# A change to a kernel

A Trainium2 kernel in raw Bass. Each change is traced through the code before it is run; then its result is given, and at the end why.

## The inputs

From the reference program:

~~~python
D_MODEL = 1024
BATCH = 1
SEQ = 512
DEPTH = 2
CHUNK = 64
Q_BLOCK = 128
EPS = 1e-6
SSD_HEAD_DIM = 64
SSD_WIDTH = D_MODEL // 2
SSD_HEADS = SSD_WIDTH // SSD_HEAD_DIM
SSD_GROUPS = 2
SSD_STATE = 64
CONV_WIDTH = 4
XBC_WIDTH = SSD_WIDTH + 2 * SSD_GROUPS * SSD_STATE
POOL_WINDOWS = (2, 4, 8, 16)
POOL_GROUPS = len(POOL_WINDOWS)
POOL_WIDTH = D_MODEL // 4
POOL_GROUP_DIM = POOL_WIDTH // POOL_GROUPS
SB_HEAD_DIM = 64
SB_WIDTH = D_MODEL // 4
SB_HEADS = SB_WIDTH // SB_HEAD_DIM
MIX_WIDTH = SSD_WIDTH + POOL_WIDTH + SB_WIDTH
IN_WIDTH = SSD_WIDTH + XBC_WIDTH + SSD_HEADS + POOL_WIDTH + 3 * SB_WIDTH
PEER_HEADS = 8
PEER_TOPK = 16
N_KEYS = 128
N_EXPERTS = N_KEYS * N_KEYS
PEER_QDIM = 256
PEER_HALF = PEER_QDIM // 2
PEER_BLOCK = 128
kernel_name = "hybrid_ssd_pool_stickbreak_peer"
_drawn_inputs = setup_inputs
def setup_inputs(seed: int = 0):
    key = jax.random.key(seed)
    ks = jax.random.split(key, 22)
    L, D = DEPTH, D_MODEL
    f32 = jnp.float32
    nrm = jax.random.normal
    dt0 = jnp.exp(jax.random.uniform(ks[9], (L, SSD_HEADS), f32,
                                     float(np.log(1e-3)), float(np.log(1e-1))))
    return {
        'x': nrm(ks[0], (BATCH, SEQ, D), f32),
        'c': nrm(ks[1], (BATCH, D), f32),
        'ada_w': nrm(ks[2], (L, D, 6 * D), f32) * (0.5 * D ** -0.5),
        'ada_b': nrm(ks[3], (L, 6 * D), f32) * 0.01,
        'mix_norm_g': 1.0 + 0.05 * nrm(ks[4], (L, D), f32),
        'ffn_norm_g': 1.0 + 0.05 * nrm(ks[5], (L, D), f32),
        'w_in': nrm(ks[6], (L, D, IN_WIDTH), f32) * D ** -0.5,
        'conv_w': nrm(ks[7], (L, CONV_WIDTH, XBC_WIDTH), f32) * CONV_WIDTH ** -0.5,
        'conv_b': nrm(ks[8], (L, XBC_WIDTH), f32) * 0.01,
        'dt_bias': dt0 + jnp.log(-jnp.expm1(-dt0)),
        'a_log': jnp.log(jax.random.uniform(ks[10], (L, SSD_HEADS), f32, 1.0, 16.0)),
        'd_skip': 1.0 + 0.05 * nrm(ks[11], (L, SSD_HEADS), f32),
        'ssd_norm_g': 1.0 + 0.05 * nrm(ks[12], (L, SSD_WIDTH), f32),
        'pool_w': nrm(ks[13], (L, POOL_GROUPS, POOL_GROUP_DIM, POOL_GROUP_DIM), f32) * POOL_GROUP_DIM ** -0.5,
        'pool_scale': 1.0 + 0.1 * nrm(ks[14], (L, POOL_WIDTH), f32),
        'w_out': nrm(ks[15], (L, MIX_WIDTH, D), f32) * MIX_WIDTH ** -0.5,
        'peer_wq': nrm(ks[16], (L, D, PEER_HEADS * PEER_QDIM), f32) * D ** -0.5,
        'peer_keys': nrm(ks[17], (L, PEER_HEADS, 2, N_KEYS, PEER_HALF), f32) * PEER_HALF ** -0.5,
        'peer_u': nrm(ks[18], (L, N_EXPERTS, D), f32) * D ** -0.5,
        'peer_v': nrm(ks[19], (L, N_EXPERTS, D), f32),
        'final_norm_g': 1.0 + 0.05 * nrm(ks[20], (D,), f32),
    }
def setup_inputs(seed=0):
    import zlib
    import numpy as np
    out = dict(_drawn_inputs(seed))
    spreads = {}
    factors = {'conv_b': 3.489}
    for name, (base, spread) in spreads.items():
        noise = np.random.default_rng([zlib.crc32(name.encode()), seed]).standard_normal(out[name].shape)
        drawn = base * np.exp(spread * noise) if base else spread * noise
        out[name] = jnp.asarray(drawn.astype(out[name].dtype))
    for name, factor in factors.items():
        out[name] = (out[name] * factor).astype(out[name].dtype)
    return out
~~~

## The kernel

This version passes the check below. Parts that the changes do not touch are left out, as marked.

~~~python
from contextlib import ExitStack, contextmanager
import concourse.bass as bass
from concourse import mybir
F32 = mybir.dt.float32
F32R = mybir.dt.float32r
U32 = mybir.dt.uint32
ALU = mybir.AluOpType
ACT = mybir.ActivationFunctionType
AX = mybir.AxisListType
P = 128
LAYERS = 2
D = 1024
KT = D // P
T = 512
NT = T // P
EPS = 1e-6
HEADS = 8
HD = 64
SB_HEADS = 4
XS0, B0, C0, XP0, Z0, Q0, K0, V0 = 0, 4, 5, 6, 8, 12, 14, 16
N_IN = 18
DT_TILE = 8
LOOSE = XP0
N_OUT = KT
N_Q = 16
N_KEYS = 128
OUT0 = N_IN
WQ0 = OUT0 + N_OUT
U0 = WQ0 + N_Q
EV0 = U0 + N_KEYS
STREAM = EV0 + N_KEYS
TAKEN = EV0
assert EV0 % 2 == 0 and U0 % 2 == 0 and WQ0 % 2 == 0 and OUT0 % 2 == 0
PAD = 16
PJW = PAD + T
ADA_W = 6 * D * KT // N_KEYS
ADA_BLOCKS = 6 * D // ADA_W
ADA_ROWS = KT // 2
ADA_TERMS = ADA_BLOCKS * KT
assert ADA_BLOCKS == N_KEYS // 8 and ADA_TERMS == N_KEYS
SEGS = 16
PH = 8
TOPK = 16
HK = PH * TOPK
assert HK == P
GROUP = 4
GROUPS = N_KEYS // GROUP
GCHUNK = 64
GCHUNKS = T // GCHUNK
QUAD = 4
QUADS = T // QUAD
G_PICK = 3
G_GATE0 = NT * G_PICK
TILE_QUADS = 2
G_GATE = QUADS // (TILE_QUADS * GROUP)
G_REST0 = G_GATE0 + G_GATE
G_CHUNK = GCHUNK // (QUAD * TILE_QUADS * GROUP)
assert G_REST0 + 2 <= GROUPS
PARAMS = [("ada_b", 48), ("g_mix", KT), ("g_ffn", KT), ("conv_w", 24), ("conv_b", 6), ("ssd_g", 4),
          ("pool_scale", 2), ("d_skip", 4), ("dt_bias", HEADS), ("a_log", HEADS),
          ("w_dt", KT * HEADS), ("pool_w", 2 * P)]
PCOL = {}
_c = 0
for _n, _w in PARAMS:
    PCOL[_n] = (_c, _w)
    _c += _w
NPAR = _c
DVE_STEPS = 460
HI_PARTS = 2 * KT + 2
ACT_STEPS = 8
class Steps:
    def __init__(self, eng, sem, settled=None):
        self.eng, self.sem, self.settled, self.base, self.n = eng, sem, settled, 0, 0
    def settle(self):
        self.eng.sem_inc(self.settled, 1)
    def link(self, ins):
        ins.then_inc(self.sem, 1)
        self.n += 1
        self.eng.wait_ge(self.sem, self.base + self.n)
    @contextmanager
    def loop(self, i, times, per):
        base, n = self.base, self.n
        self.base, self.n = base + n + i * per, 0
        yield
        assert self.n == per, (self.n, per)
        self.base, self.n = base, n + times * per
def build(nc, xT, cT, final_g, adaw, wst, params, keysT, g_dram, a_dram, outT):
    ctx = ExitStack()
    with ctx:
        def sb(name, shape, dt=F32, where=ctx):
            return where.enter_context(nc.sbuf_tensor(name, shape, dt))
        def sem(name):
            return ctx.enter_context(nc.semaphore(name))
# ... lines 94 to 97 left out
        ones = sb("ones", [P, P])
# ... lines 99 to 104 left out
        mod = sb("mod", [P, 6, KT])
        gs = sb("gs", [P, 2, KT])
        hH = sb("hH", [P, KT, T], F32R)
        hL = sb("hL", [P, KT, T], F32R)
# ... lines 109 to 111 left out
        tiny = sb("tiny", [P, 16, 32])
        def pcol(name, n=None):
            a, w = PCOL[name]
            return par[:, a:a + w]
        mixer = ExitStack()
        pj = sb("pj", [P, N_IN, PJW], where=mixer)
        h32 = sb("h32", [P, KT, T], where=mixer)
        nrm = sb("nrm", [P, 4, T], where=mixer)
        W4 = [T - P * i for i in range(NT)]
        O4 = [sum(W4[:i]) for i in range(NT)]
        WA = sum(W4)
        scan = ExitStack()
        xbc = sb("xbc", [P, 6, T], where=scan)
        xdt = sb("xdt", [P, NT, T], where=scan)
        y_tok = sb("y_tok", [P, NT, T], where=scan)
# ... lines 127 to 143 left out
        pool_c = sb("pool_c", [P, 2, PJW], where=pools)
        pooled = sb("pooled", [P, 2, T], where=pools)
        pools.close()
        nlk = [sb(f"nlk{s}", [P, WA], where=mixer) for s in range(2)]
        arg = [sb(f"arg{s}", [P, WA], where=mixer) for s in range(2)]
        mixer.close()
        mixed = h32
        router = ExitStack()
# ... lines 152 to 191 left out
        ada_acc = sb("ada_acc", [P, 6 * D], where=late)
        late.close()
        bank = [ctx.enter_context(nc.psum_tensor(f"bank{i}", [P, T], F32)) for i in range(8)]
# ... lines 195 to 202 left out
        s_adam = sem("modulation_done")
# ... lines 204 to 216 left out
        s_rhs = sem("rhs_ready")
        s_dve = sem("dve_steps")
# ... lines 219 to 245 left out
        s_ygv = sem("y_gated")
        s_ysq = sem("y_squares_ready")
        s_yss = sem("y_square_sum_done")
        s_yvar = sem("y_variance_ready")
        s_ymix = sem("y_and_pool_mixed_ready")
        s_yroot = sem("y_root_ready")
# ... lines 252 to 255 left out
        s_vtv = sem("v_tokens_ready")
# ... lines 257 to 286 left out
        def _(sp):
# ... lines 288 to 290 left out
            def load_w(l, n, s):
                sp.dma_start(w_raw[:, s, :], wst[l, n]).then_inc(s_raw[s], 16)
            def next_w(l, n, s):
                sp.wait_ge(s_wh, l * STREAM + n + 1)
                sp.wait_ge(s_wl, l * STREAM + n + 1)
                load_w(l, n + 2, s)
            def store_act(l, p, s):
                sp.wait_ge(s_taken, l * TAKEN + p * 2 + (U0 + 4))
                sp.dma_start(a_dram[p], act_out[:, s, :, :]).then_inc(s_ast[s], 16)
            def load_group(l, g, h, s):
                for q in range(2):
                    sp.wait_ge(s_ast[q], (l * GROUPS + g + 2) * 16)
                sp.dma_start(act_in[s][:, :, :, :], a_dram[bass.ds(g * 2, 2)].rearrange("q p b t -> p q b t")
                             ).then_inc(s_ain[s], 16)
                sp.dma_start(gates[s][:, :, :, :],
                             g_dram[:, :, bass.ds(g * GROUP, GROUP), :].rearrange("c p b t -> p c b t")
                             ).then_inc(s_gin[s], 16)
            def load_ada(src, cb, half, slot):
                sp.dma_start(ada_buf[:, slot, :, :], adaw[src, cb * 2 + half]).then_inc(s_ada[slot], 16)
            for c in range(4):
# ... lines 311 to 315 left out
            with sp.Fori(0, LAYERS) as l:
# ... lines 317 to 323 left out
                with sp.Fori(0, N_OUT // 2) as i:
                    for s in range(2):
                        next_w(l, i * 2 + OUT0 + s, s)
                sp.wait_ge(s_rhs, l * 3 + 2)
                sp.dma_start(keys[:, :, :], keysT[l]).then_inc(s_keys, 16)
                with sp.Fori(0, N_Q // 2) as i:
                    for s in range(2):
                        next_w(l, i * 2 + WQ0 + s, s)
                def groups(first, times):
                    with sp.Fori(first, first + times) as g:
                        for s in range(2):
                            for j in range(2):
                                next_w(l, g * GROUP + (U0 + 2 + 2 * s + j), j)
                            store_act(l, g * 2 + s, s)
                next_w(l, U0, 0)
                next_w(l, U0 + 1, 1)
                groups(0, GROUPS - 2)
                for s in range(2):
                    sp.wait_ge(s_gst[s], (l * (GCHUNKS // 2) + GCHUNKS // 2) * 16)
                for s in range(2):
                    load_group(l, s, 0, s)
                    load_ada(l, 0, s, s)
                groups(GROUPS - 2, 1)
                for j in range(2):
                    next_w(l, (EV0 - 2) + j, j)
                store_act(l, N_KEYS // 2 - 2, 0)
# ... lines 350 to 364 left out
        def _(pool):
            pool.memset(ones[:, :], 1.0).then_inc(s_const, 1)
            pool.memset(ident[:, :], 0.0).then_inc(s_const, 1)
            pool.memset(tri_le[:, :], 1.0).then_inc(s_const, 1)
            pool.memset(tri_ge[:, :], 1.0).then_inc(s_const, 1)
            pool.memset(tri_lt[:, :], 1.0).then_inc(s_const, 1)
            pool.iota(iota[:, :], pattern=[[1, P]], base=0, channel_multiplier=0,
                      allow_small_or_imprecise_dtypes=True).then_inc(s_const, 1)
            pool.iota(inv_count[:, :, :], pattern=[[0, 2], [1, T]], base=1, channel_multiplier=0,
                      allow_small_or_imprecise_dtypes=True).then_inc(s_const, 1)
            pool.wait_ge(s_const, 7)
            pool.affine_select(out=ident[:, :], in_=ident[:, :], compare_op=ALU.not_equal, fill=1.0,
                               base=0, pattern=[[-1, P]], channel_multiplier=1).then_inc(s_const, 1)
            pool.affine_select(out=tri_le[:, :], in_=tri_le[:, :], compare_op=ALU.is_ge, fill=0.0,
                               base=0, pattern=[[1, P]], channel_multiplier=-1).then_inc(s_const, 1)
            pool.affine_select(out=tri_ge[:, :], in_=tri_ge[:, :], compare_op=ALU.is_ge, fill=0.0,
                               base=0, pattern=[[-1, P]], channel_multiplier=1).then_inc(s_const, 1)
            pool.affine_select(out=tri_lt[:, :], in_=tri_lt[:, :], compare_op=ALU.is_gt, fill=0.0,
                               base=0, pattern=[[1, P]], channel_multiplier=-1).then_inc(s_const, 1)
        @block.scalar
        def _(act):
            steps = Steps(act, s_act)
            def hi(l, half, s, n=None):
                act.wait_ge(s_raw[s], (l * (STREAM // 2) + half + 1) * 16)
                if n is not None:
                    act.wait_ge(s_tile, l * STREAM + n + 1)
                nc.scalar.activation(w_hi[s][:, :, :].rearrange("p a b -> p (a b)"), w_raw[:, s, :],
                                     ACT.Copy).then_inc(s_wh, 1)
            def norm_squares(k0, k1):
                nc.scalar.activation(h32[:, k0:k1, :], x[:, k0:k1, :], ACT.Square).then_inc(s_sq, 1)
            def root(sem_in, val, src, dst, sem_out):
                act.wait_ge(sem_in, val)
                nc.scalar.activation(dst, src, ACT.Sqrt).then_inc(sem_out, 1)
            def normed_hi(l, which):
                for k in range(KT):
                    act.wait_ge(s_nrm, l * 2 * KT + (which * KT + k + 1))
                    nc.scalar.activation(hH[:, k, :], h32[:, k, :], ACT.Identity,
                                         bias=mod[:, 3 * which, k:k + 1]).then_inc(s_hh, 1)
            act.wait_ge(s_in, 48)
            nc.scalar.activation(tiny[:, 0, 0:KT], cond[:, :], ACT.Silu).then_inc(s_cond, 1)
            with act.Fori(0, LAYERS) as l:
# ... lines 406 to 413 left out
                def in_tile(half, s, n, fn=ACT.Copy):
                    hi(l, half + 1, s, n)
                    nc.scalar.activation(pj[:, n, PAD:PJW], bank[s][:, :], fn).then_inc(s_taken, 1)
# ... lines 417 to 419 left out
                for n in range(LOOSE, N_IN):
                    in_tile(n // 2, n % 2, n, ACT.Silu if Z0 <= n < Z0 + 4 else ACT.Copy)
                    if LOOSE < n <= LOOSE + 6:
                        j = n - LOOSE - 1
                        act.wait_ge(s_conv, l * 6 + j + 1)
                        nc.scalar.activation(xbc[:, j, :], xbc[:, j, :], ACT.Silu).then_inc(s_xbc, 1)
                    if n == DT_TILE + 1:
                        act.wait_ge(s_dt1, l + 1)
                        nc.scalar.activation(tiny[:, 3, :], tiny[:, 2, :], ACT.Exp)
                        nc.scalar.activation(tiny[:, 4, 0:HEADS], pcol("a_log"), ACT.Exp).then_inc(s_dt2, 1)
                        act.wait_ge(s_dt3, l + 1)
                        nc.scalar.activation(tiny[:, 6, :], tiny[:, 5, :], ACT.Ln).then_inc(s_dt4, 1)
# ... lines 432 to 436 left out
                    for g in range(2):
                        act.wait_ge(s_seg, l * 8 + tt * 2 + g + 1)
                        nc.scalar.activation(seg[:, g, :], seg[:, g, :], ACT.Exp).then_inc(s_exp, 1)
                act.wait_ge(s_ygv, l * 4 + 4)
                nc.scalar.activation(y_tok[:, :, :], xbc[:, 0:4, :], ACT.Square).then_inc(s_ysq, 1)
                root(s_yvar, l * 2 + 1, nrm[:, 0, :], nrm[:, 1, :], s_yroot)
                root(s_yvar, l * 2 + 2, nrm[:, 0, :], nrm[:, 1, :], s_yroot)
                def att_logs(h):
                    act.wait_ge(s_zv, l * 4 + h + 1)
                    if h >= 1:
                        act.wait_ge(s_nlk, l * 4 + h)
                    steps.link(nc.scalar.activation(ez[:, :], zs[h % 2][:, :], ACT.Abs))
                    steps.link(nc.scalar.activation(ez[:, :], ez[:, :], ACT.Exp, scale=-1.0))
                    nc.scalar.activation(ez[:, :], ez[:, :], ACT.Ln, bias=ones[:, 0:1]).then_inc(s_lg, 1)
                att_logs(0)
                act.wait_ge(s_ymix, l + 1)
                nc.scalar.activation(hH[:, 0:6, :], mixed[:, 0:6, :], ACT.Copy).then_inc(s_hh, 1)
                att_logs(1)
                for h in range(SB_HEADS):
                    act.wait_ge(s_arg, l * 4 + h + 1)
                    nc.scalar.activation(arg[h % 2][:, :], arg[h % 2][:, :], ACT.Exp).then_inc(s_w, 1)
                    if h + 2 < SB_HEADS:
                        att_logs(h + 2)
                act.wait_ge(s_ayv, l * 4 + 4)
                nc.scalar.activation(hH[:, 6:8, :], mixed[:, 6:8, :], ACT.Copy).then_inc(s_hh, 1)
                for n in range(N_OUT):
                    hi(l, n // 2 + (OUT0 // 2 + 1), n % 2, OUT0 + n)
                    if n % 2 == 1:
                        act.wait_ge(s_rhs, l * 3 + 2)
                        if n >= 3:
                            act.wait_ge(s_taken, l * TAKEN + (OUT0 + n - 2 + 3))
                            norm_squares(n - 3, n - 1)
                act.wait_ge(s_taken, l * TAKEN + WQ0 + 2)
                norm_squares(N_OUT - 2, N_OUT)
                root(s_var, l * 2 + 2, nrm[:, 0, :], nrm[:, 1, :], s_root)
# ... lines 472 to 477 left out
                def u_block(g, j):
                    hi(l, g * (GROUP // 2) + (U0 // 2 + j // 2 + 1), j % 2, g * GROUP + (U0 + j))
                    if j % 2 == 0:
                        act.wait_ge(s_ast[j // 2], (l * GROUPS + g + 1) * 16)
                    nc.scalar.activation(act_out[:, j // 2, j % 2, :], bank[j % 2][:, :], ACT.Gelu).then_inc(s_taken, 1)
                with act.Fori(0, NT) as tt:
# ... lines 484 to 489 left out
                    nc.scalar.activation(idxT[:, :, bass.ds(tt * P, P)],
                                         bank[2][:, 0:3 * P].rearrange("p (a b) -> p a b", a=3),
                                         ACT.Copy).then_inc(s_idx, 1)
                def store_chunk(c2, s, first):
                    if not first:
                        act.wait_ge(s_gst[s], (l * (GCHUNKS // 2) + c2) * 16)
# ... lines 496 to 525 left out
        def _(pe):
            mm = nc.tensor.matmul
            steps = Steps(pe, None, s_pset)
            def project(l, n, s):
                pe.wait_ge(s_wh, l * STREAM + n + 1)
                pe.wait_ge(s_wl, l * STREAM + n + 1)
                pe.wait_ge(s_taken, l * TAKEN + n + 1)
                for k in range(KT):
                    for a, b in ((w_hi, hH), (w_hi, hL), (w_lo, hH)):
                        last = mm(bank[s][:, :], a[s][:, k, :], b[:, k, :],
                                  start=(k == 0 and a is w_hi and b is hH),
                                  stop=(k == KT - 1 and a is w_lo))
                last.then_inc(s_tile, 1)
            def norm_sum(first):
                for k in range(KT):
                    if k % 2 == 0:
                        pe.wait_ge(s_sq, first + k // 2 + 1)
                    last = mm(bank[2][:, :], ones[:, :], h32[:, k, :], start=(k == 0), stop=(k == KT - 1))
                last.then_inc(s_ssum, 1)
# ... lines 545 to 551 left out
            pe.wait_ge(s_const, 11)
            pe.wait_ge(s_cond, 1)
            with pe.Fori(0, LAYERS) as l:
                def modulation(first, last_col):
                    for c in range(first, last_col):
                        ins = mm(bank[3][:, c:c + 1], ada_acc[:, c * P:(c + 1) * P], ones[:, 0:1], start=True, stop=True)
                    ins.then_inc(s_adam, 1)
                pe.wait_ge(s_adat, (l + 1) * ADA_TERMS)
                pe.wait_ge(s_gate, l + 1)
                modulation(0, 24)
                norm_sum(l * KT)
                modulation(24, 48)
                pe.wait_ge(s_rhs, l * 3 + 1)
                steps.settle()
                with pe.Fori(0, DT_TILE // 2) as i:
                    for s in range(2):
                        project(l, i * 2 + s, s)
                pe.wait_ge(s_h32, l + 1)
                w_dt = pcol("w_dt").rearrange("p (k h) -> p k h", k=KT)
                for tt in range(NT):
                    for k in range(KT):
# ... lines 573 to 579 left out
                mm(bank[5][:, 0:32], tri_le[:, :], tiny[:, 7, :], start=True, stop=True)
                mm(bank[5][:, 32:64], ones[:, :], tiny[:, 7, :], start=True, stop=True).then_inc(s_acs, 1)
                pe.wait_ge(s_pool, l + 1)
                pw = pcol("pool_w").rearrange("p (j c) -> p j c", j=2)
# ... lines 584 to 613 left out
                def decay_rows(tt, g):
                    for h in range(4):
                        last = mm(bank[7 if g == 0 else 2][:, h * P:(h + 1) * P],
                                  dta[:, tt, 4 * g + h:4 * g + h + 1].broadcast_to([P, P]), tri_le[:, :],
                                  start=True, stop=True)
                    last.then_inc(s_r, 1)
# ... lines 620 to 658 left out
                def att_scores(h):
                    r = slice(64 * (h % 2), 64 * (h % 2) + 64)
                    if h >= 1:
                        pe.wait_ge(s_zv, l * 4 + h)
                    for i in range(NT):
                        b, o = zb[i]
                        last = mm(bank[b][:, o:o + W4[i]], pj[r, K0 + h // 2, PAD + i * P:PAD + (i + 1) * P],
                                  pj[r, Q0 + h // 2, PAD + i * P:PJW], start=True, stop=True)
                    last.then_inc(s_z, 1)
                def att_sums(h):
                    pe.wait_ge(s_nlk, l * 4 + h + 1)
                    if h >= 1:
                        pe.wait_ge(s_arg, l * 4 + h)
                    for i in range(NT):
                        b, o = cb[i]
                        for j in range(i, NT):
                            last = mm(bank[b][:, o + (j - i) * P:o + W4[i]], tri_ge[:, :] if j == i else ones[:, :],
                                      nlk[h % 2][:, O4[j]:O4[j] + W4[j]], start=(j == i), stop=(j == NT - 1))
                    last.then_inc(s_cum, 1)
                def att_out(h):
                    r = slice(64 * (h % 2), 64 * (h % 2) + 64)
                    pe.wait_ge(s_wm, l * 4 + h + 1)
                    if h >= 2:
                        pe.wait_ge(s_ayv, l * 4 + h - 1)
                    for i in range(NT):
                        last = mm(bank[h % 2][r, i * P:T], v_tok[:, i, h * HD:(h + 1) * HD],
                                  arg[h % 2][:, O4[i]:O4[i] + W4[i]], start=(i == 0), stop=(i == NT - 1))
                    last.then_inc(s_ay, 1)
                pe.wait_ge(s_ygv, l * 4 + 4)
                att_scores(0)
                pe.wait_ge(s_ysq, l + 1)
                for g in range(2):
                    for k in range(2):
                        last = mm(bank[6 + g][:, :], ones[:, :], y_tok[:, 2 * g + k, :], start=(k == 0), stop=(k == 1))
                    last.then_inc(s_yss, 1)
                att_scores(1)
                pe.wait_ge(s_ymix, l + 1)
                pe.wait_ge(s_vtv, l + 1)
                for h in range(SB_HEADS):
                    att_sums(h)
                    if h + 2 < SB_HEADS:
                        att_scores(h + 2)
                    if h >= 1:
                        att_out(h - 1)
                att_out(SB_HEADS - 1)
                pe.wait_ge(s_rhs, l * 3 + 2)
                steps.settle()
                with pe.Fori(0, N_OUT // 2) as i:
                    for s in range(2):
                        project(l, i * 2 + (OUT0 + s), s)
                norm_sum(l * KT + KT // 2)
                pe.wait_ge(s_rhs, l * 3 + 3)
                pe.wait_ge(s_keys, (l + 1) * 16)
                steps.settle()
                def scores(n, s):
                    pe.wait_ge(s_taken, l * TAKEN + n + (WQ0 + 3))
                    pe.wait_ge(s_scv, l * N_Q + n + 1)
                    for tt in range(NT):
                        last = mm(bank[2 + s][:, tt * P:(tt + 1) * P], qT[:, s, tt * P:(tt + 1) * P],
                                  keys[:, bass.ds(n, 1), :].rearrange("p a b -> p (a b)"),
                                  start=True, stop=True)
                    last.then_inc(s_sc, 1)
                project(l, WQ0, 0)
                with pe.Fori(0, N_Q // 2 - 1) as i:
                    for s in range(2):
                        project(l, i * 2 + (WQ0 + s + 1), 1 - s)
# ... lines 725 to 748 left out
                with pe.Fori(G_REST0, GROUPS) as g:
                    for j in range(GROUP):
                        project(l, g * GROUP + (U0 + j), j % 2)
                def v_block(b, j, first=False, final=False):
                    pe.wait_ge(s_wh, l * STREAM + b + (EV0 + 1))
                    pe.wait_ge(s_wl, l * STREAM + b + (EV0 + 1))
                    pe.wait_ge(s_coef, l * N_KEYS + b + 1)
                    for k in range(KT):
                        for w, c in ((w_hi, c_hi), (w_hi, c_lo), (w_lo, c_hi)):
                            last = mm(bank[k][:, :], w[j % 2][:, k, :], c[:, j, :],
                                      start=(first and w is w_hi and c is c_hi), stop=(final and w is w_lo))
                        if final and k < KT - 1:
                            last.then_inc(s_out, 1)
                    last.then_inc(s_tile, 1)
# ... lines 763 to 773 left out
        def _(dve):
            steps = Steps(dve, s_dve, s_dset)
            link = steps.link
            v = nc.vector
            def lo(l, half, s, n=None):
                if n is not None:
                    dve.wait_ge(s_tile, l * STREAM + n + 1)
                dve.wait_ge(s_wh, l * STREAM + half * 2 + (s + 1))
                v.tensor_tensor(w_lo[s][:, :, :].rearrange("p a b -> p (a b)"), w_raw[:, s, :],
                                w_hi[s][:, :, :].rearrange("p a b -> p (a b)").bitcast(F32),
                                ALU.subtract).then_inc(s_wl, 1)
            def inv_root(psum, count, sem_var, sem_root, root_val):
                v.tensor_scalar(nrm[:, 0, :], psum, 1.0 / count, EPS, ALU.mult, ALU.add).then_inc(sem_var, 1)
                dve.wait_ge(sem_root, root_val)
                link(v.reciprocal(nrm[:, 2, :], nrm[:, 1, :]))
                link(v.tensor_tensor(nrm[:, 3, :], nrm[:, 2, :], nrm[:, 2, :], ALU.mult))
                link(v.tensor_tensor(nrm[:, 3, :], nrm[:, 3, :], nrm[:, 0, :], ALU.mult))
                link(v.tensor_scalar(nrm[:, 3, :], nrm[:, 3, :], -0.5, 1.5, ALU.mult, ALU.add))
                link(v.tensor_tensor(nrm[:, 2, :], nrm[:, 2, :], nrm[:, 3, :], ALU.mult))
            def normed(l, which):
                dve.wait_ge(s_ssum, l * 2 + which + 1)
                inv_root(bank[2][:, :], D, s_var, s_root, l * 2 + which + 1)
            def modulated(l, which):
                for k in range(KT):
                    v.scalar_tensor_tensor(h32[:, k, :], x[:, k, :], gs[:, which, k:k + 1], nrm[:, 2, :],
                                           ALU.mult, ALU.mult).then_inc(s_nrm, 1)
                for k in range(KT):
                    dve.wait_ge(s_hh, l * HI_PARTS + (which * (KT + 2) + k + 1))
                    ins = v.scalar_tensor_tensor(hL[:, k, :], h32[:, k, :], mod[:, 3 * which, k:k + 1],
                                                 hH[:, k, :].bitcast(F32), ALU.add, ALU.subtract)
                ins.then_inc(s_rhs, 1)
            dve.wait_ge(s_const, 11)
            for j, p0, w in ((0, 0, 2), (0, 64, 4), (1, 0, 8), (1, 64, 16)):
                ins = v.tensor_scalar(inv_count[p0:p0 + 64, j, :], inv_count[p0:p0 + 64, j, :], float(w), None, ALU.min)
# ... lines 808 to 813 left out
            def ada_term(done, chunks_in, cb, k, slot):
                q = k % ADA_ROWS
                if q == 0:
                    dve.wait_ge(s_ada[slot], chunks_in)
                acc = ada_acc[:, bass.ds(cb * ADA_W, ADA_W)]
                w, c = ada_buf[:, slot, q, :], tiny[:, 0, k:k + 1]
                if k == 0:
                    ins = v.tensor_scalar(acc, w, c, None, ALU.mult)
                else:
                    dve.wait_ge(s_adat, done)
                    ins = v.scalar_tensor_tensor(acc, w, c, acc, ALU.mult, ALU.add)
                ins.then_inc(s_adat, 1)
# ... lines 826 to 830 left out
            with dve.Fori(0, LAYERS) as l:
# ... lines 832 to 834 left out
                dve.wait_ge(s_par, (l + 1) * 16)
                v.memset(pj[:, :, 0:PAD], 0.0)
                normed(l, 0)
                dve.wait_ge(s_adam, l * 2 + 2)
                link(v.tensor_tensor(mod[:, :, :].rearrange("p a b -> p (a b)"), bank[3][:, 0:48], pcol("ada_b"), ALU.add))
                for w, name in ((0, "g_mix"), (1, "g_ffn")):
                    ins = v.scalar_tensor_tensor(gs[:, w, :], mod[:, 3 * w + 1, :], 1.0, pcol(name), ALU.add, ALU.mult)
                link(ins)
                modulated(l, 0)
                dve.wait_ge(s_rhs, l * 3 + 1)
                for k in range(KT):
                    ins = v.tensor_scalar(h32[:, k, :], h32[:, k, :], mod[:, 0, k:k + 1], None, ALU.add)
                ins.then_inc(s_h32, 1)
                q = lambda n: tiny[:, n, :]
                def in_lo(half, s, n):
                    lo(l, half + 1, s, n)
                def conv(j):
                    dve.wait_ge(s_taken, l * TAKEN + (XS0 + j + 3))
                    src = lambda w: pj[:, XS0 + j, PAD - 3 + w:PJW - 3 + w]
                    link(v.tensor_scalar(xbc[:, j, :], src(0), cw[:, j, 0:1], pcol("conv_b")[:, j:j + 1],
                                         ALU.mult, ALU.add))
                    for w in (1, 2):
                        link(v.scalar_tensor_tensor(xbc[:, j, :], src(w), cw[:, j, w:w + 1], xbc[:, j, :],
                                                    ALU.mult, ALU.add))
                    v.scalar_tensor_tensor(xbc[:, j, :], src(3), cw[:, j, 3:4], xbc[:, j, :],
                                           ALU.mult, ALU.add).then_inc(s_conv, 1)
                def time_step():
                    dve.wait_ge(s_dtm, l + 1)
                    bias = pcol("dt_bias").unsqueeze(1).broadcast_to([P, NT, HEADS])
                    link(v.tensor_tensor(q(1).rearrange("p (t h) -> p t h", t=NT),
                                         bank[4][:, 0:32].rearrange("p (t h) -> p t h", t=NT), bias, ALU.add))
                    v.scalar_tensor_tensor(q(2), q(1), -1.0, q(1), ALU.mult, ALU.min).then_inc(s_dt1, 1)
                    dve.wait_ge(s_dt2, l + 1)
                    v.tensor_scalar(q(5), q(3), 1.0, None, ALU.add).then_inc(s_dt3, 1)
                    dve.wait_ge(s_dt4, l + 1)
                    link(v.tensor_scalar(q(14), q(5), -1.0, None, ALU.add))
                    link(v.tensor_scalar(q(15), q(14), 0.0, None, ALU.is_equal))
                    link(v.tensor_tensor(q(14), q(14), q(15), ALU.add))
                    link(v.tensor_tensor(q(15), q(6), q(15), ALU.add))
                    link(v.reciprocal(q(14), q(14)))
                    link(v.tensor_tensor(q(15), q(15), q(14), ALU.mult))
                    link(v.tensor_tensor(q(15), q(15), q(3), ALU.mult))
                    link(v.scalar_tensor_tensor(q(1), q(1), 0.0, q(15), ALU.max, ALU.add))
                    ea = tiny[:, 4, 0:HEADS].unsqueeze(1).broadcast_to([P, NT, HEADS])
                    v.scalar_tensor_tensor(q(7).rearrange("p (t h) -> p t h", t=NT),
                                           q(1).rearrange("p (t h) -> p t h", t=NT), -1.0, ea,
                                           ALU.mult, ALU.mult).then_inc(s_dta, 1)
# ... lines 882 to 886 left out
                for n in range(LOOSE, N_IN):
                    in_lo(n // 2, n % 2, n)
                    if n < LOOSE + 6:
                        conv(n - LOOSE)
                    if n == DT_TILE:
                        time_step()
                    if n == LOOSE + 6:
                        dve.wait_ge(s_taken, l * TAKEN + (XP0 + 1 + 3))
                        link(v.tensor_tensor(pool_a[:, :, 1:], xp[:, :, 1:], xp[:, :, :PJW - 1], ALU.add))
# ... lines 896 to 905 left out
                    if n == LOOSE + 9:
                        v.tensor_tensor(pooled[:, :, :], pooled[:, :, :], xp[:, :, PAD:], ALU.subtract).then_inc(s_pool, 1)
                dve.wait_ge(s_acs, l + 1)
                link(v.tensor_copy(q(8), bank[5][:, 0:32]))
                v.tensor_copy(q(12), bank[5][:, 32:64])
                v.tensor_tensor(q(10), bank[5][:, 32:64], q(8), ALU.subtract).then_inc(s_acv, 1)
                dve.wait_ge(s_pm, l + 1)
                for j in range(2):
                    ins = v.tensor_scalar(mixed[:, 4 + j, :], bank[6 + j][:, :], pcol("pool_scale")[:, j:j + 1], None, ALU.mult)
                ins.then_inc(s_pmv, 1)
                def by_head(n, tt):
                    return tiny[:, n, tt * HEADS:(tt + 1) * HEADS].unsqueeze(2).broadcast_to([P, HEADS, HD])
                def heads(ap):
                    return ap.rearrange("p (h c) -> p h c", c=HD)
# ... lines 920 to 926 left out
                for j in range(2):
                    ins = v.tensor_copy(v_tok[:, :, j * P:(j + 1) * P], bank[j][:, :].rearrange("p (t c) -> p t c", t=NT))
                ins.then_inc(s_vtv, 1)
                for g in range(2):
                    dve.wait_ge(s_cb, l * 2 + g + 1)
# ... lines 932 to 936 left out
                for tt in range(NT):
# ... lines 938 to 971 left out
                    if tt == 0:
                        v.tensor_copy(y_tok[:, tt, :], bank[3][:, :]).then_inc(s_yv, 1)
                    else:
                        for g in range(2):
                            ins = v.tensor_tensor(heads(y_tok[:, tt, g * 256:(g + 1) * 256]), heads(bank[4 + 2 * g][:, 0:256]),
                                                  by_head(9, tt)[:, 4 * g:4 * g + 4, :], ALU.mult)
                        link(ins)
                        v.tensor_tensor(y_tok[:, tt, :], y_tok[:, tt, :], bank[3][:, :], ALU.add).then_inc(s_yv, 1)
                dve.wait_ge(s_taken, l * TAKEN + N_IN + 2)
                for j in range(4):
                    dve.wait_ge(s_yt, l * 4 + j + 1)
                    link(v.scalar_tensor_tensor(xbc[:, j, :], xbc[:, j, :], pcol("d_skip")[:, j:j + 1],
                                                bank[2 + j][:, :], ALU.mult, ALU.add))
                    v.tensor_tensor(xbc[:, j, :], xbc[:, j, :], pj[:, Z0 + j, PAD:PJW], ALU.mult).then_inc(s_ygv, 1)
                def att_scaled(h):
                    dve.wait_ge(s_z, l * 4 + h + 1)
                    for b, n, o in ((2, 512, 0), (3, 384, 512), (4, 384, 896)):
                        ins = v.tensor_scalar(zs[h % 2][:, o:o + n], bank[b][:, 0:n], HD ** -0.5, None, ALU.mult)
                    ins.then_inc(s_zv, 1)
                def att_keep(h):
                    dve.wait_ge(s_lg, l * 4 + h + 1)
                    lk = nlk[h % 2]
                    link(v.scalar_tensor_tensor(lk[:, :], zs[h % 2][:, :], 0.0, ez[:, :], ALU.max, ALU.add))
                    for i in range(NT):
                        ins = v.tensor_tensor(lk[:, O4[i]:O4[i] + P], lk[:, O4[i]:O4[i] + P], tri_lt[:, :], ALU.mult)
                    ins.then_inc(s_nlk, 1)
                def att_taken(h):
                    r = slice(64 * (h % 2), 64 * (h % 2) + 64)
                    dve.wait_ge(s_ay, l * 4 + h + 1)
                    v.tensor_copy(mixed[r, 6 + h // 2, :], bank[h % 2][r, :]).then_inc(s_ayv, 1)
                att_scaled(0)
                for g in range(2):
                    dve.wait_ge(s_yss, l * 2 + g + 1)
                    inv_root(bank[6 + g][:, :], 2 * P, s_yvar, s_yroot, l * 2 + g + 1)
                    for j in (2 * g, 2 * g + 1):
                        ins = v.scalar_tensor_tensor(mixed[:, j, :], xbc[:, j, :], pcol("ssd_g")[:, j:j + 1],
                                                     nrm[:, 2, :], ALU.mult, ALU.mult)
                    if g == 0:
                        link(ins)
                    else:
                        ins.then_inc(s_ymix, 1)
                att_scaled(1)
                dve.wait_ge(s_ymix, l + 1)
                att_keep(0)
                att_keep(1)
                for h in range(SB_HEADS):
                    w = arg[h % 2]
# ... lines 1019 to 1040 left out
                v.tensor_tensor(hL[:, 6:8, :], mixed[:, 6:8, :], hH[:, 6:8, :].bitcast(F32),
                                ALU.subtract).then_inc(s_rhs, 1)
                with dve.Fori(0, N_OUT // 2) as i:
                    for s in range(2):
# ... lines 1045 to 1047 left out
                        v.scalar_tensor_tensor(xk, bank[s][:, :], mod[:, 2, bass.ds(k, 1)], xk,
                                               ALU.mult, ALU.add).then_inc(s_taken, 1)
                normed(l, 1)
                modulated(l, 1)
# ... lines 1052 to 1078 left out
                def u_lo(g, j):
                    lo(l, g * (GROUP // 2) + (U0 // 2 + j // 2 + 1), j % 2, g * GROUP + (U0 + j))
                with dve.Fori(0, NT) as tt:
                    with steps.loop(tt, NT, 16):
                        def u_next(m):
                            u_lo(tt * G_PICK + m // GROUP, m % GROUP)
# ... lines 1085 to 1143 left out
                def coefs(h, s, j):
                    if j == 0:
                        dve.wait_ge(s_gin[s], (l * (GROUPS // 2) + h + 1) * 16)
                        dve.wait_ge(s_ain[s], (l * (GROUPS // 2) + h + 1) * 16)
                    link(v.tensor_tensor(coef[:, j % 2, :].rearrange("p (c t) -> p c t", c=GCHUNKS),
                                         act_in[s][:, j // 2, j % 2, :].rearrange("p (c t) -> p c t", c=GCHUNKS),
                                         gates[s][:, :, j, :], ALU.mult))
                    link(v.tensor_copy(c_hi[:, j, :], coef[:, j % 2, :]))
                    v.tensor_tensor(c_lo[:, j, :], coef[:, j % 2, :], c_hi[:, j, :].bitcast(F32),
                                    ALU.subtract).then_inc(s_coef, 1)
# ... lines 1154 to 1190 left out
def kernel(**inputs):
# ... lines 1192 to 1195 left out
    L = LAYERS
    def cols(v, n=KT):
        return v.reshape(L, n, P).transpose(0, 2, 1)
    def tiles(w):
        return w.reshape(L, KT, P, -1, P).transpose(0, 3, 2, 1, 4)
# ... lines 1201 to 1234 left out
    aps = [nc.dram_tensor(k, v.shape, F32, kind="ExternalInput").ap() for k, v in arrays.items()]
    g_dram = nc.dram_tensor("gate_matrices", (GCHUNKS, P, N_KEYS, GCHUNK), F32).ap()
    a_dram = nc.dram_tensor("activations", (N_KEYS // 2, P, 2, T), F32).ap()
    out = nc.dram_tensor("outT", (P, KT, T), F32, kind="ExternalOutput").ap()
# ... lines 1239 to 1243 left out
~~~

## The check

Each version is built for the chip and then run in the instruction-level simulator with its race detector on. The run must end, and the outputs must be finite and agree with the reference within bounds. A version can fail by a data race, a semaphore race, a deadlock, NaN or inf, wrong values, a read of memory that it has not written, or a refusal by the build. The simulator fills memory that was never written with NaN and refuses most reads of bytes that still belong to an earlier tile. The race detector takes semaphore waits and drains, with what follows from them, as order. Queue order serves between TensorE's matmuls and transposes, except in the row-tile case below; on another engine it does not order a compute instruction's write after an earlier compute instruction's read, whatever the distance. It also counts as data races, when nothing orders them, two engines on one PSUM bank and 32-partition quadrant, reads included; two matmuls from different row tiles of one tiling mode into one bank and quadrant; and two Pool instructions in which different Q7 cores both read or both write the same 16 partitions, the cores being counted from each operand's start partition. A wait on an engine's compute instruction covers its earlier compute instructions. Most reads of SBUF or PSUM bytes last written under another tensor's name are refused, padding included.

## Change 1, to the kernel above

~~~diff
--- before.py
+++ after.py
@@ -65,7 +65,8 @@
     PCOL[_n] = (_c, _w)
     _c += _w
 NPAR = _c
-DVE_STEPS = 460
+DVE_STEPS = 462
+RHS_PARTS = 2 * KT + 1
 HI_PARTS = 2 * KT + 2
 ACT_STEPS = 8
 class Steps:
@@ -144,8 +145,9 @@
         pool_c = sb("pool_c", [P, 2, PJW], where=pools)
         pooled = sb("pooled", [P, 2, T], where=pools)
         pools.close()
+        arg = [sb(f"arg{s}", [P, WA], where=mixer) for s in range(2)]
+        sb("to_xdt", [P, 6 * T - 2 * WA], where=mixer)
         nlk = [sb(f"nlk{s}", [P, WA], where=mixer) for s in range(2)]
-        arg = [sb(f"arg{s}", [P, WA], where=mixer) for s in range(2)]
         mixer.close()
         mixed = h32
         router = ExitStack()
@@ -324,7 +326,7 @@
                 with sp.Fori(0, N_OUT // 2) as i:
                     for s in range(2):
                         next_w(l, i * 2 + OUT0 + s, s)
-                sp.wait_ge(s_rhs, l * 3 + 2)
+                sp.wait_ge(s_rhs, l * RHS_PARTS + KT + 1)
                 sp.dma_start(keys[:, :, :], keysT[l]).then_inc(s_keys, 16)
                 with sp.Fori(0, N_Q // 2) as i:
                     for s in range(2):
@@ -337,13 +339,15 @@
                             store_act(l, g * 2 + s, s)
                 next_w(l, U0, 0)
                 next_w(l, U0 + 1, 1)
-                groups(0, GROUPS - 2)
+                groups(0, G_REST0 + 1)
                 for s in range(2):
                     sp.wait_ge(s_gst[s], (l * (GCHUNKS // 2) + GCHUNKS // 2) * 16)
-                for s in range(2):
-                    load_group(l, s, 0, s)
-                    load_ada(l, 0, s, s)
-                groups(GROUPS - 2, 1)
+                load_group(l, 0, 0, 0)
+                groups(G_REST0 + 1, 1)
+                load_ada(l, 0, 0, 0)
+                load_group(l, 1, 0, 1)
+                groups(G_REST0 + 2, GROUPS - 1 - (G_REST0 + 2))
+                load_ada(l, 0, 1, 1)
                 for j in range(2):
                     next_w(l, (EV0 - 2) + j, j)
                 store_act(l, N_KEYS // 2 - 2, 0)
@@ -437,10 +441,6 @@
                     for g in range(2):
                         act.wait_ge(s_seg, l * 8 + tt * 2 + g + 1)
                         nc.scalar.activation(seg[:, g, :], seg[:, g, :], ACT.Exp).then_inc(s_exp, 1)
-                act.wait_ge(s_ygv, l * 4 + 4)
-                nc.scalar.activation(y_tok[:, :, :], xbc[:, 0:4, :], ACT.Square).then_inc(s_ysq, 1)
-                root(s_yvar, l * 2 + 1, nrm[:, 0, :], nrm[:, 1, :], s_yroot)
-                root(s_yvar, l * 2 + 2, nrm[:, 0, :], nrm[:, 1, :], s_yroot)
                 def att_logs(h):
                     act.wait_ge(s_zv, l * 4 + h + 1)
                     if h >= 1:
@@ -448,10 +448,14 @@
                     steps.link(nc.scalar.activation(ez[:, :], zs[h % 2][:, :], ACT.Abs))
                     steps.link(nc.scalar.activation(ez[:, :], ez[:, :], ACT.Exp, scale=-1.0))
                     nc.scalar.activation(ez[:, :], ez[:, :], ACT.Ln, bias=ones[:, 0:1]).then_inc(s_lg, 1)
+                act.wait_ge(s_ygv, l * 4 + 4)
+                nc.scalar.activation(y_tok[:, :, :], xbc[:, 0:4, :], ACT.Square).then_inc(s_ysq, 1)
                 att_logs(0)
+                root(s_yvar, l * 2 + 1, nrm[:, 0, :], nrm[:, 1, :], s_yroot)
+                att_logs(1)
+                root(s_yvar, l * 2 + 2, nrm[:, 0, :], nrm[:, 1, :], s_yroot)
                 act.wait_ge(s_ymix, l + 1)
                 nc.scalar.activation(hH[:, 0:6, :], mixed[:, 0:6, :], ACT.Copy).then_inc(s_hh, 1)
-                att_logs(1)
                 for h in range(SB_HEADS):
                     act.wait_ge(s_arg, l * 4 + h + 1)
                     nc.scalar.activation(arg[h % 2][:, :], arg[h % 2][:, :], ACT.Exp).then_inc(s_w, 1)
@@ -462,7 +466,7 @@
                 for n in range(N_OUT):
                     hi(l, n // 2 + (OUT0 // 2 + 1), n % 2, OUT0 + n)
                     if n % 2 == 1:
-                        act.wait_ge(s_rhs, l * 3 + 2)
+                        act.wait_ge(s_rhs, l * RHS_PARTS + KT + 1)
                         if n >= 3:
                             act.wait_ge(s_taken, l * TAKEN + (OUT0 + n - 2 + 3))
                             norm_squares(n - 3, n - 1)
@@ -526,11 +530,13 @@
         def _(pe):
             mm = nc.tensor.matmul
             steps = Steps(pe, None, s_pset)
-            def project(l, n, s):
+            def project(l, n, s, rhs=None):
                 pe.wait_ge(s_wh, l * STREAM + n + 1)
                 pe.wait_ge(s_wl, l * STREAM + n + 1)
                 pe.wait_ge(s_taken, l * TAKEN + n + 1)
                 for k in range(KT):
+                    if rhs is not None:
+                        pe.wait_ge(s_rhs, rhs + k + 1)
                     for a, b in ((w_hi, hH), (w_hi, hL), (w_lo, hH)):
                         last = mm(bank[s][:, :], a[s][:, k, :], b[:, k, :],
                                   start=(k == 0 and a is w_hi and b is hH),
@@ -558,14 +564,15 @@
                     ins.then_inc(s_adam, 1)
                 pe.wait_ge(s_adat, (l + 1) * ADA_TERMS)
                 pe.wait_ge(s_gate, l + 1)
-                modulation(0, 24)
+                modulation(0, 2 * KT)
                 norm_sum(l * KT)
-                modulation(24, 48)
-                pe.wait_ge(s_rhs, l * 3 + 1)
-                steps.settle()
-                with pe.Fori(0, DT_TILE // 2) as i:
+                modulation(2 * KT, 4 * KT)
+                project(l, 0, 0, rhs=l * RHS_PARTS)
+                project(l, 1, 1)
+                with pe.Fori(1, DT_TILE // 2) as i:
                     for s in range(2):
                         project(l, i * 2 + s, s)
+                modulation(4 * KT, 6 * KT)
                 pe.wait_ge(s_h32, l + 1)
                 w_dt = pcol("w_dt").rearrange("p (k h) -> p k h", k=KT)
                 for tt in range(NT):
@@ -678,6 +685,8 @@
                 def att_out(h):
                     r = slice(64 * (h % 2), 64 * (h % 2) + 64)
                     pe.wait_ge(s_wm, l * 4 + h + 1)
+                    if h == 0:
+                        pe.wait_ge(s_ymix, l + 1)
                     if h >= 2:
                         pe.wait_ge(s_ayv, l * 4 + h - 1)
                     for i in range(NT):
@@ -687,13 +696,12 @@
                 pe.wait_ge(s_ygv, l * 4 + 4)
                 att_scores(0)
                 pe.wait_ge(s_ysq, l + 1)
+                pe.wait_ge(s_vtv, l + 1)
                 for g in range(2):
                     for k in range(2):
-                        last = mm(bank[6 + g][:, :], ones[:, :], y_tok[:, 2 * g + k, :], start=(k == 0), stop=(k == 1))
+                        last = mm(bank[g][:, :], ones[:, :], y_tok[:, 2 * g + k, :], start=(k == 0), stop=(k == 1))
                     last.then_inc(s_yss, 1)
                 att_scores(1)
-                pe.wait_ge(s_ymix, l + 1)
-                pe.wait_ge(s_vtv, l + 1)
                 for h in range(SB_HEADS):
                     att_sums(h)
                     if h + 2 < SB_HEADS:
@@ -701,15 +709,13 @@
                     if h >= 1:
                         att_out(h - 1)
                 att_out(SB_HEADS - 1)
-                pe.wait_ge(s_rhs, l * 3 + 2)
+                pe.wait_ge(s_rhs, l * RHS_PARTS + KT + 1)
                 steps.settle()
                 with pe.Fori(0, N_OUT // 2) as i:
                     for s in range(2):
                         project(l, i * 2 + (OUT0 + s), s)
                 norm_sum(l * KT + KT // 2)
-                pe.wait_ge(s_rhs, l * 3 + 3)
                 pe.wait_ge(s_keys, (l + 1) * 16)
-                steps.settle()
                 def scores(n, s):
                     pe.wait_ge(s_taken, l * TAKEN + n + (WQ0 + 3))
                     pe.wait_ge(s_scv, l * N_Q + n + 1)
@@ -718,7 +724,7 @@
                                   keys[:, bass.ds(n, 1), :].rearrange("p a b -> p (a b)"),
                                   start=True, stop=True)
                     last.then_inc(s_sc, 1)
-                project(l, WQ0, 0)
+                project(l, WQ0, 0, rhs=l * RHS_PARTS + KT + 1)
                 with pe.Fori(0, N_Q // 2 - 1) as i:
                     for s in range(2):
                         project(l, i * 2 + (WQ0 + s + 1), 1 - s)
@@ -799,9 +805,8 @@
                                            ALU.mult, ALU.mult).then_inc(s_nrm, 1)
                 for k in range(KT):
                     dve.wait_ge(s_hh, l * HI_PARTS + (which * (KT + 2) + k + 1))
-                    ins = v.scalar_tensor_tensor(hL[:, k, :], h32[:, k, :], mod[:, 3 * which, k:k + 1],
-                                                 hH[:, k, :].bitcast(F32), ALU.add, ALU.subtract)
-                ins.then_inc(s_rhs, 1)
+                    v.scalar_tensor_tensor(hL[:, k, :], h32[:, k, :], mod[:, 3 * which, k:k + 1],
+                                           hH[:, k, :].bitcast(F32), ALU.add, ALU.subtract).then_inc(s_rhs, 1)
             dve.wait_ge(s_const, 11)
             for j, p0, w in ((0, 0, 2), (0, 64, 4), (1, 0, 8), (1, 64, 16)):
                 ins = v.tensor_scalar(inv_count[p0:p0 + 64, j, :], inv_count[p0:p0 + 64, j, :], float(w), None, ALU.min)
@@ -835,13 +840,12 @@
                 dve.wait_ge(s_par, (l + 1) * 16)
                 v.memset(pj[:, :, 0:PAD], 0.0)
                 normed(l, 0)
-                dve.wait_ge(s_adam, l * 2 + 2)
-                link(v.tensor_tensor(mod[:, :, :].rearrange("p a b -> p (a b)"), bank[3][:, 0:48], pcol("ada_b"), ALU.add))
-                for w, name in ((0, "g_mix"), (1, "g_ffn")):
-                    ins = v.scalar_tensor_tensor(gs[:, w, :], mod[:, 3 * w + 1, :], 1.0, pcol(name), ALU.add, ALU.mult)
-                link(ins)
+                dve.wait_ge(s_adam, l * 3 + 1)
+                m1 = mod[:, 0:2, :].rearrange("p a b -> p (a b)")
+                link(v.tensor_tensor(m1, bank[3][:, 0:2 * KT], pcol("ada_b")[:, 0:2 * KT], ALU.add))
+                link(v.scalar_tensor_tensor(gs[:, 0, :], mod[:, 1, :], 1.0, pcol("g_mix"), ALU.add, ALU.mult))
                 modulated(l, 0)
-                dve.wait_ge(s_rhs, l * 3 + 1)
+                dve.wait_ge(s_rhs, l * RHS_PARTS + KT)
                 for k in range(KT):
                     ins = v.tensor_scalar(h32[:, k, :], h32[:, k, :], mod[:, 0, k:k + 1], None, ALU.add)
                 ins.then_inc(s_h32, 1)
@@ -889,6 +893,10 @@
                     if n < LOOSE + 6:
                         conv(n - LOOSE)
                     if n == DT_TILE:
+                        dve.wait_ge(s_adam, l * 3 + 3)
+                        m2 = mod[:, 2:6, :].rearrange("p a b -> p (a b)")
+                        link(v.tensor_tensor(m2, bank[3][:, 2 * KT:6 * KT], pcol("ada_b")[:, 2 * KT:6 * KT], ALU.add))
+                        link(v.scalar_tensor_tensor(gs[:, 1, :], mod[:, 4, :], 1.0, pcol("g_ffn"), ALU.add, ALU.mult))
                         time_step()
                     if n == LOOSE + 6:
                         dve.wait_ge(s_taken, l * TAKEN + (XP0 + 1 + 3))
@@ -1002,17 +1010,17 @@
                 att_scaled(0)
                 for g in range(2):
                     dve.wait_ge(s_yss, l * 2 + g + 1)
-                    inv_root(bank[6 + g][:, :], 2 * P, s_yvar, s_yroot, l * 2 + g + 1)
+                    inv_root(bank[g][:, :], 2 * P, s_yvar, s_yroot, l * 2 + g + 1)
                     for j in (2 * g, 2 * g + 1):
                         ins = v.scalar_tensor_tensor(mixed[:, j, :], xbc[:, j, :], pcol("ssd_g")[:, j:j + 1],
                                                      nrm[:, 2, :], ALU.mult, ALU.mult)
                     if g == 0:
                         link(ins)
+                        att_keep(0)
+                        att_scaled(1)
                     else:
                         ins.then_inc(s_ymix, 1)
-                att_scaled(1)
                 dve.wait_ge(s_ymix, l + 1)
-                att_keep(0)
                 att_keep(1)
                 for h in range(SB_HEADS):
                     w = arg[h % 2]
~~~

### Trace

1. Hunks in order.
- Constants: `DVE_STEPS` 460 to 462; new `RHS_PARTS` = 17.
- Allocation: `arg` first, a pad `to_xdt` of 6T − 2·WA columns, then `nlk`.
- SP: `s_rhs` wait rescaled; `groups` split into three calls; `load_group` and `load_ada` moved earlier.
- ACT: `Square`, the two `root` calls and `att_logs(0/1)` reordered; `s_rhs` wait rescaled.
- PE: `project` gains per-k `s_rhs` waits; `modulation` split in three (bank 3, `s_adam`); two `steps.settle()` calls removed; y square sums move from banks 6/7 to banks 0/1; `s_vtv` and `s_ymix` waits moved.
- DVE: `s_rhs` raised once per k; `mod` and `gs` computed in two parts from bank 3; `inv_root` reads `bank[g]`; `att_keep(0)` and `att_scaled(1)` move into g == 0.

2. `s_rhs` counts. Per layer: `modulated(l,0)` gives 8 (values 1..8), the `hL[:, 6:8, :]` line gives 9, `modulated(l,1)` gives 10..17. The total is 17 = `RHS_PARTS`. `project(l,0,0,rhs=17l)` waits for 17l+1..17l+8. The waits at `KT + 1` ask for 9, the mixed write. `project(l, WQ0, 0, rhs=17l+9)` waits for 10..17. All increments come from DVE, and each wait names the intended writer.

3. Link count. The head of the layer had two links (`mod`, then `link(ins)`) and still has two. The `n == DT_TILE` block adds two. 460 + 2 = 462, matching the new constant.

4. `s_adam` counts. There are now three increments per layer: l·3+1 after columns 0:16, l·3+2 after 16:32, l·3+3 after 32:48. The DVE wait `l * 3 + 3` before the `m2` read covers all three groups. Does it deadlock? PE reaches the third `modulation` after tile 7, which needs `lo` for tile 7, issued by DVE at n = 6. The DVE wait stands at n = 8, later, so no cycle forms.

5. Bank 3 at the head of layer 0. PE order: `modulation(0, 16)` raises `s_adam` to 1; `norm_sum(0)` writes bank 2 and raises `s_ssum` to 1; `modulation(16, 32)` then issues 16 matmuls `mm(bank[3][:, c:c + 1], ...)`, c = 16..31, over all 128 partitions, with no wait in front. DVE order: `normed(l, 0)` waits for `s_ssum` ≥ 1, then `dve.wait_ge(s_adam, l * 3 + 1)`, then reads `bank[3][:, 0:2 * KT]`.

6. Is that read ordered against the matmuls into columns 16..31? The DVE waits cover the last `norm_sum` matmul and everything before it on PE. The second `modulation` comes after it and raises `s_adam` to 2, but DVE waits only for 1. The chain through `s_root` goes ACT → `s_var` → DVE and carries nothing from PE later than `s_ssum`. In the other direction, PE's next wait on DVE is `s_rhs` inside `project`, after the second `modulation`. Neither side precedes the other.

7. The columns are disjoint (0:16 against 16:32), but bank and quadrants are the same. The Trainium skill, page "PSUM — Partial Sum Buffer", states that two engines on one bank and 32-partition quadrant collide even on different columns, and that guarding must be by bank and quadrant. The check counts this as a data race. The earlier version waited for `l * 2 + 2`, the last modulation group, before its single read; that cover is gone. The 16 small matmuls probably finish while `inv_root` runs, yet no semaphore establishes it, so the race is reported on every schedule, in layer 0 before any projection.

8. Third `modulation` against the same read. `project(l,0,0)` waits for `s_rhs` ≥ 1, raised by a DVE instruction later than the linked `m1` read. That write is ordered after the read.

9. Early `project` and `hH`. `hL[:, k]` waits for `s_hh` of part k, so `s_rhs` value k+1 covers `hH[:, k]` as well. `project(l,1,1)` follows the k = 7 wait on the same queue. The in-place `h32` update waits for 17l+8 on DVE, the last `hL` read.

10. Removed settles. `steps.settle()` raises `s_pset`; two of the three printed calls go. Any waiter on `s_pset` lies in left-out lines and is not judged.

11. y sums in banks 0/1. The `v_tok` copy reads `bank[j]`, and `pe.wait_ge(s_vtv, l + 1)` now precedes the writes. `att_out(0)` waits for `s_ymix`, raised after both `inv_root` reads, and `att_out(1)` follows it in PE order. The banks in `cb` are left out; `att_sums(0)` no longer waits for `s_ymix`, but the y sums have left banks 6/7.

12. Cycle test of the reordered attention start, l = 0. PE: `att_scores(0)`, waits `s_ysq`, sums, `att_scores(1)` (needs `s_zv` 1). ACT: Square, `att_logs(0)` (needs `s_zv` 1, from `att_scaled(0)`), root 1 (`s_yvar` 1). DVE: `inv_root` g0, `att_keep(0)` (`s_lg` 1), `att_scaled(1)` (`s_z` 2). ACT: `att_logs(1)` needs `s_zv` 2 and `s_nlk` 1, both given before `inv_root` g1, then root 2. Every wait is met in turn. Root 2 writes `nrm[:, 1, :]` after `s_yvar` 2, which follows the g0 reciprocal on DVE.

13. Aliasing. WA = 512+384+256+128 = 1280; 2·1280 + 512 = 3072 = 6T. If this region starts where `xbc` does, `arg` and the pad overlay `xbc` and `nlk` starts on `xdt`, so the earlier `att_keep(0)` leaves `xbc`, still read at g = 1, untouched. `arg` is first written after `dve.wait_ge(s_ymix, l + 1)`. The pad takes 2 KiB per partition; the total cannot be formed. The placement of `zs` and `ez` is left out.

14. SP split. G_GATE0 = 12, G_GATE = 128/8 = 16, G_REST0 = 28, GROUPS = 32. The calls are `groups(0,29)`, `groups(29,1)`, `groups(30,1)`, covering g = 0..30 as before. `load_group(l,0,0,0)` waits for `s_ast[q]` ≥ 32 with the preload offset, met long before. Whether `act_in`, `gates` and `ada_buf` overlay buffers still live at group 29 depends on left-out allocations; `store_chunk` is also left out.

15. Weighing. The counts in steps 2–4 agree and step 12 finds no cycle. The unordered pair of steps 5–7, PE writing bank 3 columns 16..31 while DVE reads columns 0..15, is certain on every schedule and occurs at the start of layer 0, ahead of the open points in steps 10, 13 and 14. The forecast is a PSUM bank conflict reported as a data race.

Verdict before the run: it fails with a data race (chance of passing: 4 in 100).

### Result

The version failed with a data race.

~~~text
PsumBankConflict: PSUM bank conflict (core 0): DVE READ(bank3) and the earlier PE WRITE(bank3) both use PSUM bank 3, partitions 0-31, and nothing orders them: the earlier instruction is PE instruction #40 and engine DVE is only synchronized with PE instructions through #24.
Prior Instruction I-2579 :  PE Matmult out=[dt.float32@bank3_set+31:[[512, 128], [1, 1]]] in=[dt.float32@ones_set:[[128, 128], [1, 1]], dt.float32@ada_acc_set+3968:[[6144, 128], [1, 128]]] start_tensor_calc=True stop_tensor_calc=True tile_size=(128, 128) tile_position=(0, 0)  update:S[modulation_done]++1
Current Instruction I-4972 : DVE TensorTensor wait:S[modulation_done]>=R[DVE_tmp_4969] out=[dt.float32@mod_set:[[48, 128], [1, 16]]] in=[dt.float32@bank3_set:[[512, 128], [1, 16]], dt.float32@par_set:[[440, 128], [1, 16]]] op=AluOpType.add  update:S[dve_steps]++1
~~~

## Trying a fix

Steps 5 to 7 found this. PE instruction #40, writing bank 3 column 31, closes `modulation(2 * KT, 4 * KT)`; the DVE TensorTensor is the 16-column `m1` read, synchronized only through #24. That read must wait for the second `s_adam` increment; the third modulation already follows it.

~~~diff
--- before.py
+++ after.py
@@ -841,5 +841,5 @@
                 v.memset(pj[:, :, 0:PAD], 0.0)
                 normed(l, 0)
-                dve.wait_ge(s_adam, l * 3 + 1)
+                dve.wait_ge(s_adam, l * 3 + 2)
                 m1 = mod[:, 0:2, :].rearrange("p a b -> p (a b)")
                 link(v.tensor_tensor(m1, bank[3][:, 0:2 * KT], pcol("ada_b")[:, 0:2 * KT], ALU.add))
~~~

The wait covers both modulations issued before `project`, so no bank 3 write is open during the `m1` read. PE reaches the second increment without waiting for that read, so no cycle arises, and no count or space changes. The third group follows `s_rhs` increments that come after the read. What remains is a fault hidden so far: waiters on `s_pset`, or the SP loads moved earlier onto buffers whose allocations are left out. A pass is likelier than not. Chance of passing: 76 in 100.

The patched version passed the check.

The patched version passed, which confirms the cause, though it was not run on a chip. The patch cures the fault: the wait also covers the second group. It gives up only the overlap of the `m1` read with that group. Moving `modulation(2 * KT, 4 * KT)` below `project(l, 0, 0, rhs=l * RHS_PARTS)` would also order it (not run).

The forecast's "the SP loads moved earlier" is false in the plural: only `load_group(l, 0, 0, 0)` moves earlier. Its doubts were guesses at left-out lines.

## Why change 1 failed

Two engines may not use one PSUM bank and quadrant with nothing ordering them, disjoint columns included. The check states this, as does the Trainium skill, page "PSUM — Partial Sum Buffer". Before the change, the wait `l * 2 + 2` covered the last modulation group.

By that page a chip would raise `PSUM_COLLISION` and could return wrong reads if the accesses overlapped in time. No semaphore excludes that overlap (not run on a chip).

The trace in hindsight. Steps 5 to 7 decided it and named the pair in the message.

Step 4 is false in "`lo` for tile 7, issued by DVE at n = 6": `in_lo(3, 0, 6)` calls `lo` with half 4, waits for `s_wh` 9 and fills `w_lo[0]` for tile 8. Tile 7's call comes earlier, likely in left-out lines; the no-cycle finding holds.

Step 6 is false in "ACT → `s_var` → DVE": DVE raises `s_var` and ACT answers with `s_root`. Its finding that nothing later from PE is carried holds. It is also false in "PE's next wait on DVE is `s_rhs`": `project` first waits for `s_wl`, which DVE raises in `lo`. That wait too comes after the second `modulation`, so it does not order the pair either.

Step 1 is false in "`load_group` and `load_ada` moved earlier": only `load_group(l, 0, 0, 0)` moves earlier, to before group 29. `load_ada(l, 0, 0, 0)` and `load_group(l, 1, 0, 1)` still follow group 29, and `load_ada(l, 0, 1, 1)` moves later, to after group 30.

Steps 10, 11, 13 and 14 rested partly on left-out lines. The patched version keeps those changes and passed, which closes the doubts for the simulator's check. No second fault was reported.

To carry over. When a group of matmuls into one PSUM bank is split so that another engine can read the first part early, check that the reader's wait covers, or a later wait holds back, every other matmul into that bank and quadrant. Disjoint columns give no protection; a different bank or a different quadrant does.
